# A change to a kernel

A Trainium2 kernel in Tile for eight cores. Each change is traced through the code before it is run; then its result is given, and at the end why.

## The inputs

From the reference program:

~~~python
D_MODEL = 1024
BATCH = 1
SEQ = 512
DEPTH = 2
GRID_W = 64
CTX_LEN = 256
MIX_WIDTH = D_MODEL
RET_WIDTH = MIX_WIDTH // 2
RET_HEADS = 8
RET_HEAD_DIM = RET_WIDTH // RET_HEADS
FOURIER_WIDTH = MIX_WIDTH // 4
FOURIER_GROUPS = 4
CONV_WIDTH = MIX_WIDTH // 4
CONV_GROUPS = 4
CHUNK = 128
ROPE_BASE = 10000.0
FFN_HIDDEN = ((8 * D_MODEL // 3 + 127) // 128) * 128
EPS = 1e-6
Q0 = 0
K0 = Q0 + RET_WIDTH
V0 = K0 + RET_WIDTH
G0 = V0 + RET_WIDTH
F0 = G0 + RET_WIDTH
CB0 = F0 + FOURIER_WIDTH
CC0 = CB0 + CONV_WIDTH
CH0 = CC0 + CONV_WIDTH
IN_WIDTH = CH0 + CONV_WIDTH
kernel_name = 'hybrid_retention_fourier_shortconv_dit'
_drawn_inputs = setup_float32
def setup_float32(seed: int = 0) -> dict:
    key = jax.random.key(0)
    ks = jax.random.split(key, 14)
    f32 = jnp.float32
    def nrm(k, shape, scale):
        return jax.random.normal(k, shape, f32) * scale
    base = np.log(2.0 ** (5.0 + np.arange(RET_HEADS)) - 1.0).astype(np.float32)
    return {
        'x': nrm(ks[0], (BATCH, SEQ, D_MODEL), 1.0),
        'c': nrm(ks[1], (BATCH, D_MODEL), 1.0),
        'ctx': nrm(ks[2], (BATCH, CTX_LEN, D_MODEL), 1.0),
        'c_ctx': nrm(ks[3], (D_MODEL,), 1.0),
        'w_mod': nrm(ks[4], (DEPTH, D_MODEL, 6 * D_MODEL), D_MODEL ** -0.5),
        'b_mod': nrm(ks[5], (DEPTH, 6 * D_MODEL), 0.02),
        'w_in': nrm(ks[6], (DEPTH, D_MODEL, IN_WIDTH), D_MODEL ** -0.5),
        'ret_decay_logit': jnp.asarray(base) + nrm(ks[7], (DEPTH, 2, RET_HEADS), 0.1),
        'mix_conv_w': nrm(ks[8], (DEPTH, 3, CONV_WIDTH), 3 ** -0.5),
        'w_out': nrm(ks[9], (DEPTH, MIX_WIDTH, D_MODEL), MIX_WIDTH ** -0.5),
        'ffn_w_up': nrm(ks[10], (DEPTH, D_MODEL, 2 * FFN_HIDDEN), D_MODEL ** -0.5),
        'ffn_conv_w': nrm(ks[11], (DEPTH, 3, 2 * FFN_HIDDEN), 3 ** -0.5),
        'ffn_w_down': nrm(ks[12], (DEPTH, FFN_HIDDEN, D_MODEL), FFN_HIDDEN ** -0.5),
        'final_norm_g': 1.0 + nrm(ks[13], (D_MODEL,), 0.05),
    }
def setup_float32(seed=0):
    import zlib
    import numpy as np
    out = dict(_drawn_inputs(seed))
    spreads = {}
    factors = {}
    for name, (base, spread) in spreads.items():
        noise = np.random.default_rng([zlib.crc32(name.encode()), seed]).standard_normal(out[name].shape)
        drawn = base * np.exp(spread * noise) if base else spread * noise
        out[name] = __import__('jax').numpy.asarray(drawn.astype(out[name].dtype))
    for name, factor in factors.items():
        out[name] = (out[name] * factor).astype(out[name].dtype)
    return out
def setup_inputs():
    return {k: jnp.asarray(v).astype(jnp.bfloat16) for k, v in setup_float32(0).items()}
~~~

## The kernel

This version passes the check below. Parts that the changes do not touch are left out, as marked.

~~~python
import numpy as np
import ml_dtypes
import concourse.bass as bass
from concourse import mybir
F32 = mybir.dt.float32
BF = mybir.dt.bfloat16
ALU = mybir.AluOpType
ACTF = mybir.ActivationFunctionType
AXES = ("core_a", "core_b", "hbm")
GROUPS = [list(range(8))]
EPS = 1e-6
HP = 352
PS = (128, 128, 96)
def input_shard_spec():
    return {
        "c": (None, AXES),
        "c_ctx": (AXES,),
        "w_mod": (None, AXES, None),
        "ret_decay_logit": (None, None, AXES),
        "mix_conv_w": (None, None, AXES),
        "ffn_w_down": (None, AXES, None),
    }
def _bf(a):
    return np.ascontiguousarray(a.astype(ml_dtypes.bfloat16))
def _tables():
    tau = np.arange(256)[:, None].astype(np.float64)
    s = np.arange(256)[None, :].astype(np.float64)
    ae = 2 * np.pi * tau * (2 * s) / 512
    ao = 2 * np.pi * tau * (2 * s + 1) / 512
    dft = np.stack([np.cos(ae), -np.sin(ae), np.cos(ao), -np.sin(ao)], axis=1)
    dft = dft.reshape(2, 128, 4, 256).transpose(1, 0, 2, 3)
    c = np.arange(64)[:, None].astype(np.float64)
    ch = np.zeros((8, 64, 64))
    for r in range(8):
        cp = (r % 2) * 32 + np.arange(32)[None, :]
        ch[r, :, :32] = np.cos(2 * np.pi * c * cp / 64) / 8
        ch[r, :, 32:] = np.sin(2 * np.pi * c * cp / 64) / 8
    t = np.arange(512)
    freq = 10000.0 ** (-np.arange(16) / 16.0)
    ang = np.concatenate([(t // 64)[:, None] * freq, (t % 64)[:, None] * freq], axis=1).T
    cos = np.tile(np.cos(ang), (4, 1))
    sin = np.concatenate([-np.sin(ang), np.sin(ang)] * 2, axis=0)
    rope = np.stack([cos, sin], axis=1)
    perm = np.zeros((128, 128))
    for m in range(128):
        b, d = divmod(m, 64)
        perm[b * 64 + (d + 32) % 64, m] = 1.0
    misc = np.concatenate([np.eye(128), perm], axis=1)
    return _bf(dft), _bf(ch), _bf(rope), _bf(misc)
def kernel(tc, ins, outs):
    nc = tc.nc
    out = outs[0]
    dft_np, ch_np, rope_np, misc_np = _tables()
    dft_d = nc.inline_tensor(dft_np, name="dft_tab")
    ch_d = nc.inline_tensor(ch_np, name="ch_tab")
    rope_d = nc.inline_tensor(rope_np, name="rope_tab")
    misc_d = nc.inline_tensor(misc_np, name="misc_tab")
    pid = nc.sync.partition_id()
    import contextlib
    from concourse.mybir import EngineType as ET
    with contextlib.ExitStack() as es:
        es.enter_context(tc.manual_schedule(engines={ET.PE, ET.DVE, ET.Activation, ET.SP}))
        W = es.enter_context(tc.sbuf_pool(name="w", bufs=1))
        X = es.enter_context(tc.sbuf_pool(name="xch", bufs=1))
        T = es.enter_context(tc.sbuf_pool(name="tmp", bufs=2))
        PM = es.enter_context(tc.psum_pool(name="pm", bufs=4))
        PA = es.enter_context(tc.psum_pool(name="pa", bufs=2))
        PT = es.enter_context(tc.psum_pool(name="pt", bufs=1))
        PJ = es.enter_context(tc.psum_pool(name="pj", bufs=1))
        dma = nc.sync.dma_start
        V = nc.vector
        misc = W.tile([128, 256], BF, name="misc")
        cc_raw = W.tile([128, 2], BF, name="cc_raw")
        xnat = W.tile([128, 1024], BF, name="xnat")
        wmc = {}
        def load_wm(l, c):
            t = X.tile([128, 2048], BF, name=f"wm{l}{c}", tag="wm", bufs=3)
            if l:
                V.memset(t[0:1, 0:1], 0.0)
            dma(out=t[:], in_=ins["w_mod"][l, :, c * 2048:(c + 1) * 2048])
            wmc[l, c] = t
        brow = W.tile([96, 128], BF, name="brow")
        dl = W.tile([128, 4], BF, name="dl")
        cwrow = W.tile([6, 2, HP], BF, name="cwrow")
        grow = W.tile([8, 128], BF, name="grow")
        mcw = W.tile([128, 6], BF, name="mcw")
        rope = W.tile([128, 2, 512], BF, name="rope")
        dft = W.tile([128, 2, 4, 256], BF, name="dft")
        chd = W.tile([64, 64], BF, name="chd")
        wi = [W.tile([128, 8, 224], BF, name=f"wi{l}") for l in range(2)]
        wv = [W.tile([128, 8, 192], BF, name=f"wv{l}") for l in range(2)]
        wf = [W.tile([128, 8, 64], BF, name=f"wf{l}") for l in range(2)]
        wo = [W.tile([128, 1024], BF, name=f"wo{l}") for l in range(2)]
        wu = [W.tile([128, 8, 2, HP], BF, name=f"wu{l}") for l in range(2)]
        wd = [W.tile([128, 3, 1024], BF, name=f"wd{l}") for l in range(2)]
        def load_wi(l, part):
            src = ins["w_in"][l].rearrange("(k p) n -> p k n", p=128)
            if part == 0:
                for (w_, o, n, base) in ((wi, 0, 64, 0), (wi, 64, 64, 512)):
                    dma(out=w_[l][:, :, o:o + n], in_=src[:, :, bass.ds(pid * 64 + base, n)])
                for (o, base) in ((192, 2304), (128, 2560), (160, 2816)):
                    dma(out=wi[l][:, :, o:o + 32], in_=src[:, :, bass.ds(pid * 32 + base, 32)])
                return
            if part == 1:
                dma(out=wf[l][:], in_=src[:, :, bass.ds((pid // 2) * 64 + 2048, 64)])
                return
            for (w_, o, n, base) in ((wv, 0, 64, 1024), (wv, 128, 64, 1536)):
                dma(out=w_[l][:, :, o:o + n], in_=src[:, :, bass.ds(pid * 64 + base, n)])
        def load_wo(l):
            dma(out=wo[l][0:64, :], in_=ins["w_out"][l, bass.ds(pid * 64, 64), :])
            dma(out=wo[l][96:128, :], in_=ins["w_out"][l, bass.ds(pid * 32 + 512, 32), :])
            dma(out=wo[l][64:96, :], in_=ins["w_out"][l, bass.ds(pid * 32 + 768, 32), :])
        def load_up(l, k):
            src = ins["ffn_w_up"][l].rearrange("(k p) n -> p k n", p=128)
            dma(out=wu[l][:, k:k + 4, 0, :], in_=src[:, k:k + 4, bass.ds(pid * HP, HP)])
            dma(out=wu[l][:, k:k + 4, 1, :], in_=src[:, k:k + 4, bass.ds(pid * HP + 2816, HP)])
        def load_down(l):
            for k in range(3):
                dma(out=wd[l][:PS[k], k, :], in_=ins["ffn_w_down"][l, 128 * k:128 * k + PS[k], :])
        nc.scalar.dma_start(out=cc_raw[:, 0:1], in_=ins["c"].rearrange("o p -> p o"))
        nc.scalar.dma_start(out=cc_raw[:, 1:2], in_=ins["c_ctx"].rearrange("(p o) -> p o", o=1))
        nc.scalar.dma_start(out=dl[:], in_=ins["ret_decay_logit"].rearrange("l d o -> o (l d)").broadcast_to([128, 4]))
        dma(out=xnat[0:32, :], in_=ins["ctx"][0, bass.ds(pid * 32, 32), :])
        dma(out=xnat[32:64, :], in_=ins["x"][0, bass.ds(pid * 32, 32), :])
        dma(out=xnat[64:96, :], in_=ins["x"][0, bass.ds(pid * 32 + 256, 32), :])
        load_wm(0, 0)
        dma(out=misc[:], in_=misc_d[:, :])
        dma(out=brow[:], in_=ins["b_mod"].rearrange("l (t c) -> (l t) c", c=128))
        dma(out=chd[:], in_=ch_d[bass.ds(pid, 1), :, :].rearrange("o a b -> (o a) b"))
        load_wi(0, 0)
        ident = misc[:, 0:128]
        perm = misc[:, 128:256]
        def ag(dst, src, pat, stream):
            with tc.collective(replica_groups=GROUPS, shared_outs=[dst], sems=1, stream=stream) as cc:
                (r,) = cc.sems
                inc = cc.remote_dma_broadcast_einops(dst, src, remote_sem=r, repeat=pat)
                cc.wait_inc(r, inc, acquire=[dst])
        def ag2(dst, src, stream):
            with tc.collective(replica_groups=GROUPS, shared_outs=[dst[:]], sems=1, stream=stream) as cc:
                (r,) = cc.sems
                inc = cc.remote_dma_broadcast_einops(dst[:], src, remote_sem=r, repeat="R (p f) c -> S (R p) f c",
                                                     sizes={"f": 2})
                cc.wait_inc(r, inc, acquire=[dst[:]])
        def a2a(dst, src, stream):
            with tc.collective(replica_groups=GROUPS, shared_outs=[dst], sems=1, stream=stream) as cc:
                (r,) = cc.sems
                inc = cc.remote_dma_broadcast_einops(dst, src, remote_sem=r, rearrange="R p S f -> S p R f")
                cc.wait_inc(r, inc, acquire=[dst])
        BN = "CAB"
        I32 = mybir.dt.int32
        C0, C1, C2 = 0.63541677, -0.04858394, 0.00166861
        SV = float(np.sqrt(C2 * 2.0 ** -64))
        QA = C1 * 2.0 ** -64 / SV
        QB = C0 * 2.0 ** -64
        pend = []
        def tick():
            if pend:
                pend.pop(0)()
        def drain():
            while pend:
                tick()
        def neg_rsqrt(src, n, rows=128):
            xe = T.tile([rows, n], F32, name="rq_x", tag=f"rq_x{n}")
            t = T.tile([rows, n], F32, name="rq_t", tag=f"rq_t{n}")
            w = T.tile([rows, n], F32, name="rq_w", tag=f"rq_w{n}")
            r = T.tile([rows, n], F32, name="rq_r", tag=f"rq_r{n}", bufs=3)
            V.tensor_scalar(out=xe[:], in0=src, scalar1=EPS, scalar2=None, op0=ALU.add)
            tick()
            V.tensor_scalar(out=t[:].bitcast(I32), in0=xe[:].bitcast(I32), scalar1=1, scalar2=-1,
                            op0=ALU.logical_shift_right, op1=ALU.bitwise_xor)
            tick()
            V.scalar_tensor_tensor(out=w[:], in0=t[:], scalar=2.0 ** -64, in1=t[:], op0=ALU.mult, op1=ALU.mult)
            tick()
            V.scalar_tensor_tensor(out=w[:], in0=w[:], scalar=SV * 2.0 ** -64, in1=xe[:], op0=ALU.mult, op1=ALU.mult)
            tick()
            V.scalar_tensor_tensor(out=w[:], in0=w[:], scalar=QA, in1=w[:], op0=ALU.add, op1=ALU.mult)
            tick()
            V.scalar_tensor_tensor(out=r[:], in0=w[:], scalar=QB, in1=t[:], op0=ALU.add, op1=ALU.mult)
            tick()
            return r
        epsb = W.tile([128, 1], F32, name="epsb")
        V.memset(epsb[:], EPS)
        def root_a(src, n, rows=128):
            r = T.tile([rows, n], F32, name="rt", tag=f"rt{n}", bufs=3)
            nc.scalar.activation(r[:], src, ACTF.Sqrt, bias=epsb[:rows])
            return r
        def root(src, n, rows=128):
            r = root_a(src, n, rows)
            V.reciprocal(r[:], r[:])
            return r
        def preload(f):
            nc.scalar.activation(dmy[:], lnb[:] if f == ACTF.Silu else epsb[:], f)
        ones = W.tile([128, 128], BF, name="ones")
        V.memset(ones[:], 1.0 / 1024)
        nid = W.tile([128, 128], F32, name="nid")
        lnb = W.tile([128, 1], F32, name="lnb")
        V.memset(lnb[:], float(np.log(0.125)))
        warm_ = W.tile([128, 512], BF, name="warm")
        V.memset(warm_[:], 0.0)
        dmy = W.tile([128, 1], F32, name="dmy")
        nc.scalar.activation(dmy[:], lnb[:], ACTF.Silu)
        cs = W.tile([128, 2], BF, name="cs")
        nc.scalar.activation(cs[:], cc_raw[:], ACTF.Silu)
        pj = PJ.tile([128, 512], F32, name="pj")
        def warm(n):
            for _ in range(n):
                nc.tensor.matmul(pj[:], lhsT=warm_[:, 0:128], rhs=warm_[:], start=True, stop=True)
        nb = W.tile([128, 96], F32, name="nb")
        mod = [W.tile([128, 48, 2], F32, name=f"mod{l}") for l in range(2)]
        mrc = {}
        def mods_send(l, t0, t1, stream):
            mods_go(l, t0, t1, stream, mods_mm(l, t0, t1))
        def mods_mm(l, t0, t1):
            n = t1 - t0
            if l:
                pm_ = PM.tile([128, n, 2], F32, name="pmod", tag="mm")
            else:
                pm_ = PT.tile([128, n, 2], F32, name="pmod", tag="pt")
            for j in range(n):
                nc.tensor.matmul(pm_[:, j, :], lhsT=wmc[l, (t0 + j) // 16][:, ((t0 + j) % 16) * 128:((t0 + j) % 16 + 1) * 128],
                                 rhs=cs[:], start=True, stop=True)
            return pm_
        def mods_go(l, t0, t1, stream, pm_):
            n = t1 - t0
            snd = X.tile([128, n * 2], F32, name=f"ms{l}_{t0}")
            rcv = X.tile([128, 8, n * 2], F32, name=f"mr{n}", tag="mr")
            V.tensor_copy(snd[:], pm_[:].rearrange("p a b -> p (a b)"))
            ag(rcv[:], snd[:], "R p f -> S p R f", stream)
            mrc[l, t0] = rcv
        def mods_recv(l, t0, t1):
            n = t1 - t0
            m = mod[l][:, t0:t1, :]
            V.tensor_reduce(out=m.rearrange("p a b -> p (a b)"), in_=mrc[l, t0][:].rearrange("p r f -> p f r"),
                            axis=mybir.AxisListType.X, op=ALU.add)
            V.tensor_tensor(out=m, in0=nb[:, l * 48 + t0:l * 48 + t1].unsqueeze(2).to_broadcast([128, n, 2]), in1=m,
                            op=ALU.subtract)
        NU = 896
        dif = X.tile([128, NU], F32, name="dif")
        nc.gpsimd.iota(dif[:], pattern=[[1, NU]], base=-384, channel_multiplier=-1,
                       allow_small_or_imprecise_dtypes=True)
        Gm = [W.tile([128, NU], BF, name=f"G{l}") for l in range(2)]
        Gc = [W.tile([128, 640], BF, name=f"Gc{l}") for l in range(2)]
        def mask_a(l):
            a = X.tile([128, NU], F32, name="ma", bufs=2)
            nc.scalar.activation(a[:], dif[:], ACTF.Copy, scale=ld[:, 2 * l:2 * l + 1])
            return a
        def mask_e(l):
            lf, nlb = ld[:, 2 * l:2 * l + 1], nl[:, 2 * l + 1:2 * l + 2]
            e1 = X.tile([128, 640], BF, name="e1")
            e2 = X.tile([128, 640], BF, name="e2")
            nc.scalar.activation(e1[:], dif[:, 0:640], ACTF.Exp, bias=eb_[:, 2 * l:2 * l + 1], scale=lf)
            nc.scalar.activation(e2[:], dif[:, 0:640], ACTF.Exp, bias=eb_[:, 2 * l + 1:2 * l + 2], scale=nlb)
            nc.gpsimd.tensor_tensor(out=Gc[l][:], in0=e1[:], in1=e2[:], op=ALU.add)
        def mask_min(l, a):
            V.scalar_tensor_tensor(out=a[:], in0=dif[:], scalar=nl[:, 2 * l + 1:2 * l + 2], in1=a[:],
                                   op0=ALU.mult, op1=ALU.min)
        def mask_fin(l, a):
            nc.scalar.activation(Gm[l][:], a[:], ACTF.Exp, bias=lnb[:])
            V.scalar_tensor_tensor(out=Gm[l][:, 384:512], in0=ident, scalar=0.125, in1=Gm[l][:, 384:512],
                                   op0=ALU.mult, op1=ALU.add)
        z = W.tile([128, 4], F32, name="dz")
        za = W.tile([128, 4], F32, name="dza")
        ld = W.tile([128, 4], F32, name="ld")
        V.tensor_scalar(out=z[:], in0=dl[:], scalar1=0.0, scalar2=None, op0=ALU.min)
        V.scalar_tensor_tensor(out=za[:], in0=z[:], scalar=2.0, in1=dl[:], op0=ALU.mult, op1=ALU.subtract)
        nl = W.tile([128, 4], F32, name="nl")
        eb_ = W.tile([128, 4], F32, name="eb_")
        def decay_scalars():
            V.tensor_tensor(out=ld[:], in0=z[:], in1=za[:], op=ALU.subtract)
            V.tensor_scalar(out=nl[:], in0=ld[:], scalar1=-1.0, scalar2=None, op0=ALU.mult)
            for l in range(2):
                V.tensor_scalar(out=eb_[:, 2 * l:2 * l + 1], in0=ld[:, 2 * l:2 * l + 1], scalar1=512.0,
                                scalar2=lnb[:], op0=ALU.mult, op1=ALU.add)
                V.tensor_scalar(out=eb_[:, 2 * l + 1:2 * l + 2], in0=ld[:, 2 * l + 1:2 * l + 2], scalar1=256.0,
                                scalar2=lnb[:], op0=ALU.mult, op1=ALU.add)
        sqn = T.tile([96, 1024], BF, name="sqn", tag="xh", bufs=2)
        msn = T.tile([96, 1], F32, name="msn", bufs=1)
        preload(ACTF.Exp)
        nc.scalar.activation(sqn[:], xnat[0:96, :], ACTF.Square, scale=1.0 / 32, accum_out=msn[:])
        nc.scalar.activation(za[:], za[:], ACTF.Exp)
        nc.scalar.activation(za[:], za[:], ACTF.Ln, bias=1.0)
        preload(ACTF.Exp)
        rn = neg_rsqrt(msn[:], 1, 96)
        xh = T.tile([96, 1024], BF, name="xh", tag="xh", bufs=2)
        V.tensor_scalar(out=xh[:], in0=xnat[0:96, :], scalar1=rn[:], scalar2=None, op0=ALU.mult)
        mods_send(0, 0, 16, "M")
        decay_scalars()
        def bt(ap):
            return ap.unsqueeze(2).to_broadcast([128, 8, 32])
        def bk(ap):
            return ap.unsqueeze(1).to_broadcast([128, 8, 32])
        ptx = PM.tile([128, 8, 96], BF, name="ptx", tag="mm")
        for k in range(8):
            nc.tensor.transpose(ptx[:, k, :], xh[:, k * 128:(k + 1) * 128], ident[0:96, 0:96])
        xg = [None] * 3
        def send_x(b):
            hs = X.tile([128, 8, 32], BF, name=f"hs{b}")
            if b == 1:
                nc.scalar.copy(hs[:], ptx[:, :, 32 * b:32 * b + 32])
            else:
                V.tensor_copy(hs[:], ptx[:, :, 32 * b:32 * b + 32])
            hb = X.tile([128, 8, 8, 32], BF, name=f"h{b}")
            ag(hb[:], hs[:], "R p a b -> S p R a b", BN[b])
            xg[b] = hb
        send_x(0)
        V.memset(wf[0][0:1, 0, 0:1], 0.0)
        load_wi(0, 1)
        load_wi(0, 2)
        dma(out=mcw[0:32, :], in_=ins["mix_conv_w"].rearrange("l t c -> c (l t)"))
        send_x(1)
        xall = W.tile([128, 3, 8, 32], F32, name="xall")
        xr = [xall[:, b] for b in range(3)]
        xrp = {}
        def load_xr_pe():
            p = PM.tile([128, 8, 96], BF, name="ptr", tag="mm")
            for k in range(8):
                nc.tensor.transpose(p[:, k, :], xnat[0:96, k * 128:(k + 1) * 128], ident[0:96, 0:96])
            xrp[0] = p
        def load_xr_out():
            V.tensor_copy(xall[:].rearrange("p b k t -> p k b t"), xrp[0][:].rearrange("p k (b t) -> p k b t", b=3))
        pb = PT.tile([128, 96], BF, name="pb", tag="pt")
# ... lines 322 to 331 left out
        def prep_wi_t(l):
            p1 = (PA if l else PM).tile([64, 8, 128], BF, name="pwf", tag="pa" if l else "mm")
            for k in range(8):
                nc.tensor.transpose(p1[:, k, :], wf[l][:, k, :], ident)
            return p1
        def prep_wi_a(l):
            prep_wi_c(l, prep_wi_t(l))
        def prep_wi_c(l, p1):
            wfT = T.tile([64, 8, 128], BF, name="wfT", tag="xh", bufs=2)
            V.tensor_copy(wfT[:], p1[:])
            wfT_[l] = wfT
        def prep_wi_b(l):
            p2 = PM.tile([128, 8, 64], F32, name="mm", tag="mm")
            for k in range(8):
                nc.tensor.matmul(p2[:, k, :], lhsT=wfT_[l][:, k, :], rhs=chd[:], start=True, stop=True)
            nc.scalar.copy(wv[l][:, :, 64:128], p2[:])
        hbuf = {}
        psh = W.tile([128, 8, 2], F32, name="psh")
        def modulate(b, na=0, np_=0):
            s = 0 if b > 0 else 1
            hm = X.tile([128, 8, 256], BF, name=f"hm{b}", tag=f"rc{b}")
            for k in range(8):
# ... lines 354 to 357 left out
                else:
                    eng = nc.gpsimd if k >= 8 - na - np_ else V
                    eng.tensor_scalar(out=o_, in0=xg[b][:, :, k, :], scalar1=sc_, scalar2=mod[0][:, k, s:s + 1],
                                      op0=ALU.mult, op1=ALU.subtract)
            hbuf[b] = hm[:].rearrange("p k t -> p k t")
        def gate(ap, after=None):
            if after is None:
                V.memset(ap, 0.0)
            else:
                V.tensor_copy(ap, after)
        def loads0():
            gate(rope[0:1, 0, 0:1])
            dma(out=rope[:], in_=rope_d[:, :, :])
            load_wm(0, 1)
            load_wm(0, 2)
            cwsrc = ins["ffn_conv_w"].rearrange("l t c -> (l t) c")
            dma(out=cwrow[:, 0, :], in_=cwsrc[:, bass.ds(pid * HP, HP)])
            dma(out=cwrow[:, 1, :], in_=cwsrc[:, bass.ds(pid * HP + 2816, HP)])
            dma(out=dft[:], in_=dft_d[:, :, :, :])
            load_wo(0)
        def loads0_ffn():
            gate(wu[0][0:1, 0, 0, 0:1])
            load_up(0, 0)
            load_up(0, 4)
            for h in range(3):
                load_wm(1, h)
            load_wi(1, 1)
        mcwf = W.tile([128, 6], F32, name="mcwf")
        dg = W.tile([128, 6, 32], BF, name="dg")
        def prep_dg():
            nc.gpsimd.tensor_copy(mcwf[0:32, :], mcw[0:32, :])
            for j in range(6):
                nc.gpsimd.tensor_scalar(out=dg[0:32, j, :], in0=ident[0:32, 0:32], scalar1=mcwf[0:32, j:j + 1],
                                        scalar2=None, op0=ALU.mult)
        rbuf, upre = {}, {}
        racc = {}
        def red_pre(b):
            ps = PA.tile([128, 8, 32], F32, name="psum_r", tag="pa")
            nc.tensor.matmul(ps[:].rearrange("p a b -> p (a b)"), lhsT=nid[:], rhs=xr[b].rearrange("p a b -> p (a b)"),
                             start=True, stop=False)
            racc[b] = ps
        def red_sum(b):
            pre = b in racc
            ps = racc.pop(b) if pre else PA.tile([128, 8, 32], F32, name="psum_r", tag="pa")
            for r in range(8):
                nc.tensor.matmul(ps[:].rearrange("p a b -> p (a b)"), lhsT=ident, rhs=rbuf[b][:, r, :],
                                 start=(r == 0 and not pre), stop=(r == 7))
            return ps, pre
        def red(b, mod_sc):
            red_fin(b, mod_sc, red_sum(b))
        def red_fin(b, mod_sc, acc):
            s = 0 if b > 0 else 1
            ps, pre = acc
            sq = T.tile([128, 8, 32], BF, name="sq", bufs=3)
            u = T.tile([128, 8, 32], F32, name="upre", bufs=3)
            if pre:
                nc.scalar.activation(sq[:], ps[:], ACTF.Square)
                V.tensor_tensor(out=u[:], in0=ps[:], in1=bt(mod_sc(s)), op=ALU.mult)
                upre[b] = (sq, u, ps)
                return
            V.tensor_tensor(out=xr[b], in0=xr[b], in1=ps[:], op=ALU.subtract)
            nc.scalar.activation(sq[:], xr[b], ACTF.Square)
            nc.gpsimd.tensor_tensor(out=u[:], in0=xr[b], in1=bt(mod_sc(s)), op=ALU.mult)
            upre[b] = (sq, u, None)
        def sc_of(l, which):
            o = 24 * which + 8
            return lambda s: mod[l][:, o:o + 8, s]
        def nrm(b, l, which, fill=None):
            s = 0 if b > 0 else 1
            sq, u, acc = upre[b]
            ps = PT.tile([128, 32], F32, name="pn", tag="pt")
# ... lines 429 to 436 left out
            hs = X.tile([128, 32, 8] if which == 0 else [128, 8, 32], BF, name=f"hs{b}")
            h1 = T.tile([128, 8, 32], F32, name="h1")
# ... lines 439 to 445 left out
            if which == 0:
                hb = X.tile([128, 8, 32, 8], BF, name=f"h{b}")
                hbuf[b] = hb[:].rearrange("p r t k -> p k (r t)")
            else:
                hb = X.tile([128, 8, 8, 32], BF, name=f"h{b}")
                hbuf[b] = hb[:].rearrange("p r k t -> p k r t")
            ag(hb[:], hs[:], "R p a b -> S p R a b", BN[b])
        def proj_evac(b, l, goff, snd, ps, d, on_dve):
            s = 0 if b > 0 else 1
            if on_dve:
                V.tensor_tensor(out=snd[:, :, d:d + 2, :].rearrange("p s d t -> p d s t"),
                                in0=ps[:].rearrange("p d (s t) -> p d s t", s=8),
                                in1=mod[l][:, goff + d:goff + d + 2, s].unsqueeze(2).unsqueeze(3)
                                .to_broadcast([128, 2, 8, 32]), op=ALU.mult)
            else:
                for i in range(2):
                    nc.scalar.activation(snd[:, :, d + i, :], ps[:, i, :].rearrange("p (s t) -> p s t", s=8),
                                         ACTF.Copy, scale=mod[l][:, goff + d + i, s:s + 1])
        def proj_end(b, snd):
            rc = X.tile([128, 8, 256], BF, name=f"rc{b}")
            a2a(rc[:], snd[:].rearrange("p s d t -> p s (d t)"), BN[b])
            rbuf[b] = rc
        def proj_send(b, l, goff, lhs_fn, rhs_fn, nk, mid=None):
            snd = X.tile([128, 8, 8, 32], BF, name=f"sd{b}")
            pss = []
            for k in range(nk):
                for d in range(0, 8, 2):
                    if k == 0:
                        pss.append(PM.tile([128, 2, 256], F32, name="mm", tag="mm"))
# ... lines 475 to 483 left out
        NB = (256, 512)
        qT = [W.tile([64, n], BF, name=f"qT{i}") for i, n in enumerate(NB)]
        kT = W.tile([64, 768], BF, name="kT")
        vf = W.tile([128, 6, 192], BF, name="vf")
        sg = W.tile([128, 6, 64], BF, name="sg")
        ccb = W.tile([96, 768], BF, name="ccb")
        zp = [W.tile([32, n + 2], BF, name=f"zp{i}") for i, n in enumerate(NB)]
        for i, n in enumerate(NB):
            nc.gpsimd.memset(zp[i][:, 0:1], 0.0)
            nc.gpsimd.memset(zp[i][:, n + 1:n + 2], 0.0)
        y = [W.tile([128, n], BF, name=f"y{i}") for i, n in enumerate(NB)]
        def hk(b, k):
            return hbuf[b][:, k]
        qk_ = {}
        def inproj_q(b, l, kv_only=False):
            ps = PM.tile([128, 256], F32, name="mm", tag="mm")
            for k in range(8):
                nc.tensor.matmul(ps[:], lhsT=wi[l][:, k, 0:128], rhs=hk(b, k), start=(k == 0), stop=(k == 7))
            if b == 0:
                if not kv_only:
                    nc.scalar.copy(qT[0][:, :], ps[0:64, :])
                nc.scalar.copy(kT[:, 0:256], ps[64:128, :])
                return None
            qk = T.tile([128, 256], BF, name="qk")
            nc.scalar.copy(qk[:], ps[:])
            return qk
        def inproj_a(b, l, kv_only=False, mid=None, post=None):
            c0 = 256 * b
# ... lines 512 to 515 left out
            if not kv_only:
                pc = PM.tile([96, 256], F32, name="mm", tag="mm")
# ... lines 518 to 521 left out
            if b > 0:
                pr = PA.tile([128, 256], F32, name="prope", tag="pa")
                nc.tensor.matmul(pr[:], lhsT=perm, rhs=qk[:], start=True, stop=True)
                ra = T.tile([128, 256], BF, name="ra")
                rb = T.tile([128, 256], BF, name="rb")
# ... lines 527 to 536 left out
        def inproj_b(b, l, kv_only=False, mid=None):
            nv = 64 if kv_only else 192
            pv = PM.tile([128, 2, 192], F32, name="mm", tag="mm")
            for j in range(2):
                if j and mid:
                    mid()
                for k in range(8):
                    nc.tensor.matmul(pv[:, j, 0:nv], lhsT=hbuf[b][:, k, 128 * j:128 * j + 128], rhs=wv[l][:, k, 0:nv],
                                     start=(k == 0), stop=(k == 7))
            V.tensor_copy(vf[:, 2 * b:2 * b + 2, 0:nv], pv[:, :, 0:nv])
        def inproj(b, l, kv_only=False):
            inproj_a(b, l, kv_only)
            inproj_b(b, l, kv_only)
        def gates(i):
            t0, nt = ((0, 2), (2, 4))[i]
            nc.scalar.activation(sg[:, t0:t0 + nt, :], vf[:, t0:t0 + nt, 128:192], ACTF.Silu)
        sts = {}
        def score(i, l, j, how="dve"):
            n = NB[i]
            ps = PM.tile([128, n], F32, name="mm", tag="mm")
# ... lines 557 to 562 left out
            st = T.tile([128, n], BF, name="st", tag=f"st{i}", bufs=6 if i else 2)
            if how == "dve":
                V.tensor_tensor(out=st[:], in0=ps[:], in1=g, op=ALU.mult)
            else:
                sr = T.tile([128, n], BF, name="sr", bufs=3)
                nc.scalar.copy(sr[:], ps[:])
                (nc.gpsimd if how == "pool" else V).tensor_tensor(out=st[:], in0=sr[:], in1=g, op=ALU.mult)
            sts[i, j] = st
        po_, pg_, rr_ = {}, {}, {}
        def ov(i, tiles, first, last, halves=(0, 2)):
            for t0 in halves[:NB[i] // 256]:
                if first:
                    po_[i, t0] = PA.tile([128, 2, 64], F32, name="po", tag="pa")
                po = po_[i, t0]
                for jj, j in enumerate(tiles):
                    for t in range(2):
                        nc.tensor.matmul(po[:, t, :], lhsT=sts[i, j][:, 128 * (t0 + t):128 * (t0 + t) + 128],
                                         rhs=vf[:, j, 0:64], start=(first and jj == 0 and t == 0),
                                         stop=(last and jj == len(tiles) - 1 and t == 1))
        def head_sq(i, t0):
            osq = T.tile([128, 2, 64], F32, name="osq")
            nc.scalar.activation(osq[:], po_[i, t0][:], ACTF.Square, scale=0.125)
            ms = T.tile([128, 2], F32, name="ms", bufs=3)
            V.tensor_reduce(out=ms[:], in_=osq[:], axis=mybir.AxisListType.X, op=ALU.add)
            return ms
        def head_mul(i, t0, rr):
            g0 = t0 if i == 0 else t0 + 2
            pg = T.tile([128, 2, 64], BF, name="pg")
            V.tensor_tensor(out=pg[:], in0=po_[i, t0][:], in1=sg[:, g0:g0 + 2, :], op=ALU.mult)
            V.reciprocal(rr[:], rr[:])
            yn = T.tile([128, 2, 64], BF, name="yn", bufs=3)
            for t in range(2):
                V.tensor_scalar(out=yn[:, t, :], in0=pg[:, t, :], scalar1=rr[:, t:t + 1], scalar2=None, op0=ALU.mult)
            rr_[i, t0] = yn
        def head_norm(i, t0=0):
            ms = head_sq(i, t0)
            head_mul(i, t0, root_a(ms[:], 2))
        def head_out(i, t0=0):
            py = PM.tile([64, 2, 128], BF, name="mm", tag="mm")
            for t in range(2):
                nc.tensor.transpose(py[:, t, :], rr_[i, t0][:, t, :], ident)
            nc.scalar.mul(y[i][0:64, 128 * t0:128 * t0 + 256], py[:].rearrange("p a b -> p (a b)"), 1.0)
        def mconv(i, l):
            n = NB[i]
            c0 = 0 if i == 0 else 256
            pc = PM.tile([128, n], F32, name="mm", tag="mm")
            for t in range(3):
                nc.tensor.matmul(pc[64:96, :], lhsT=dg[0:32, 3 * l + t, :], rhs=zp[i][:, t:t + n],
                                 start=(t == 0), stop=(t == 2), tile_position=(0, 64))
            return pc
        def mconv_out(i, pc):
            n = NB[i]
            c0 = 0 if i == 0 else 256
            V.tensor_tensor(out=y[i][64:96, :], in0=pc[64:96, :], in1=ccb[64:96, c0:c0 + n], op=ALU.mult)
        fs_ = {}
        def four_prep():
            fs = T.tile([128, 2, 2, 64], BF, name="fs", bufs=1)
            V.tensor_tensor(out=fs[:, 0], in0=vf[:, 2:4, 64:128], in1=vf[:, 4:6, 64:128], op=ALU.add)
            V.tensor_tensor(out=fs[:, 1], in0=vf[:, 2:4, 64:128], in1=vf[:, 4:6, 64:128], op=ALU.subtract)
            fs_[0] = fs
        def four(i):
            if i == 0:
                pf = PT.tile([128, 256], F32, name="pf", tag="pt")
# ... lines 626 to 630 left out
            else:
                fs = fs_[0]
                pf = PT.tile([128, 2, 256], F32, name="pf", tag="pt")
# ... lines 634 to 640 left out
        def four_out():
            nc.scalar.mul(y[1][96:128, :].rearrange("p (s e) -> p e s", e=2), fs_[1][96:128, :, :], 512.0 ** -0.5)
        wsnd = {}
        def wout(b, l, ds=(0, 2, 4, 6), engs=(0, 1, 0, 1)):
            i, z0 = (0, 0) if b == 0 else (1, 256 * (b - 1))
            if ds[0] == 0:
                wsnd[b] = X.tile([128, 8, 8, 32], BF, name=f"sd{b}")
            for d, e in zip(ds, engs):
                ps = PM.tile([128, 2, 256], F32, name="mm", tag="mm")
                for j in range(2):
                    nc.tensor.matmul(ps[:, j, :], lhsT=wo[l][:, (d + j) * 128:(d + j) * 128 + 128],
                                     rhs=y[i][:, z0:z0 + 256], start=True, stop=True)
                proj_evac(b, l, 16, wsnd[b], ps, d, e)
            if ds[-1] == 6:
                proj_end(b, wsnd[b])
# ... lines 656 to 680 left out
        cw = W.tile([128, 3, 2, 6], F32, name="cw")
        dcv = W.tile([128, 2, 3, 3, 128], BF, name="dcv")
        def prep_dcv(l):
            for p in range(1 if l else 0, 3):
                for t in range(3):
                    V.tensor_scalar(out=dcv[:PS[p], l, p, t, 0:PS[p]], in0=ident[:PS[p], :PS[p]],
                                    scalar1=cw[:PS[p], p, 1, 3 * l + t:3 * l + t + 1], scalar2=None, op0=ALU.mult)
        def prep_cw():
            pc = PT.tile([128, 3, 2, 6], BF, name="pcw", tag="pt")
            for k in range(3):
                for v in range(2):
                    nc.tensor.transpose(pc[:PS[k], k, v, :], cwrow[:, v, 128 * k:128 * k + PS[k]], ident[0:6, 0:6])
            V.tensor_copy(cw[:, 0:2], pc[:, 0:2])
            V.tensor_copy(cw[:96, 2], pc[:96, 2])
        ub = [W.tile([128, 3, 2, n + 2], BF, name=f"ub{i}") for i, n in enumerate(NB)]
        for i, n in enumerate(NB):
            nc.gpsimd.memset(ub[i][:, :, :, 0:1], 0.0)
            nc.gpsimd.memset(ub[i][:, :, :, n + 1:n + 2], 0.0)
        aT = [W.tile([128, 3, n], BF, name=f"aT{i}") for i, n in enumerate(NB)]
        def up(b, l, p, mid=None):
            i, z0 = (0, 0) if b == 0 else (1, 256 * (b - 1))
            m = PS[p]
            ps = PM.tile([128, 2, 256], F32, name="mm", tag="mm")
            for v in range(2):
                if v and mid:
                    mid()
                for k in range(8):
                    nc.tensor.matmul(ps[:m, v, :], lhsT=wu[l][:, k, v, 128 * p:128 * p + m], rhs=hk(b, k),
                                     start=(k == 0), stop=(k == 7))
            nc.scalar.copy(ub[i][:m, p, :, 1 + z0:1 + z0 + 256], ps[:m])
        cvs = {}
        def fconv_mid(b, l, p, on_pe):
            i = 0 if b == 0 else 1
            t0, t1 = ((0, 256), (0, 255), (255, 512))[b]
            m = PS[p]
            cv = T.tile([128, 2, 258], BF, name="cv", bufs=3)
            for v in ((0,) if on_pe else (1, 0)):
                nc.scalar.activation(cv[:m, v, 0:t1 - t0], ub[i][:m, p, v, t0 + 1:t1 + 1], ACTF.Copy,
                                     scale=cw[:m, p, v, 3 * l + 1:3 * l + 2])
            cvs[b, p] = (cv, on_pe)
        def fconv(b, l, p):
# ... lines 722 to 726 left out
            sl = T.tile([128, 258], BF, name="sl")
            if on_pe:
                pg = PA.tile([128, 257], F32, name="pgc", tag="pa")
# ... lines 730 to 732 left out
            def tap(t, v):
                V.scalar_tensor_tensor(out=cv[:m, v, 0:n], in0=ub[i][:m, p, v, t0 + t:t1 + t],
                                       scalar=cw[:m, p, v, 3 * l + t:3 * l + t + 1], in1=cv[:m, v, 0:n],
                                       op0=ALU.mult, op1=ALU.add)
            def fin():
                nc.scalar.activation(sl[:m, 0:n], pg[:m, 0:n] if on_pe else cv[:m, 1, 0:n], ACTF.Silu)
                V.tensor_tensor(out=aT[i][:m, p, t0:t1], in0=cv[:m, 0, 0:n], in1=sl[:m, 0:n], op=ALU.mult)
            return [lambda t=t, v=v: tap(t, v) for v in ((0,) if on_pe else (1, 0)) for t in (0, 2)] + [fin]
        def fconv_all(b, l, p):
            for f in fconv(b, l, p):
                f()
        def down(b, l, mid=None):
            i, z0 = (0, 0) if b == 0 else (1, 256 * (b - 1))
            proj_send(b, l, 40, lambda k, d: wd[l][:PS[k], k, d * 128:d * 128 + 128],
                      lambda k: aT[i][:PS[k], k, z0:z0 + 256], 3, mid)
        mods_recv(0, 0, 16)
        V.tensor_scalar(out=psh[:], in0=mod[0][:, 0:8, :], scalar1=-1.0, scalar2=None, op0=ALU.mult)
        load_xr_pe()
        load_xr_out()
        warm(5)
        modulate(0, 2)
        loads0()
        modulate(1, 2)
        inproj_a(0, 0, post=lambda: prep_wi_a(0))
        modulate(2, 3)
        inproj_a(1, 0, mid=lambda: prep_wi_b(0))
        a1 = mask_a(1)
        mask_e(1)
        prep_dg()
        inproj_b(0, 0)
        mask_min(0, a0)
        mask_min(1, a1)
        inproj_b(1, 0)
        mods_send(0, 16, 48, "M")
        loads0_ffn()
        mask_fin(0, a0)
        mask_fin(1, a1)
        inproj_a(2, 0)
        inproj_b(2, 0)
        preload(ACTF.Silu)
        four_prep()
        score(1, 0, 2, "pool")
        score(1, 0, 3)
        score(1, 0, 4, "pool")
        score(1, 0, 5)
        score(1, 0, 0, "act")
        score(1, 0, 1)
        mods_recv(0, 16, 48)
        gates(1)
        gates(0)
        preload(ACTF.Sqrt)
        four(1)
        finish_mix(0, (2, 3, 5, 1, 0, 4), True)
        red(1, sc_of(0, 1))
        ov(0, (0, 1), True, True)
        ctx = {}
        def fill_mix():
            ctx["ms"] = head_sq(0, 0)
            ctx["rr"] = root_a(ctx["ms"][:], 2)
        nrm(1, 0, 1, fill_mix)
        gate(wv[1][0:1, 0, 0:1])
        load_wi(1, 2)
        gate(wd[0][0:1, 0, 0:1])
        load_down(0)
        head_mul(0, 0, ctx["rr"])
        warm(3)
        pmod1 = mods_mm(1, 0, 48)
        mods_go(1, 0, 48, "M", pmod1)
        prep_cw()
        head_out(0)
        acc2 = red_sum(2)
        wout(0, 0, engs=(1, 0, 1, 0))
        red_fin(2, sc_of(0, 1), acc2)
        def ffn_chain(units, l, pe_units, hooks=None):
            prev = None
            for n_, u in enumerate(units):
                up(u[0], l, u[1])
                first = prev not in pe_units
                if first:
                    fconv_mid(u[0], l, u[1], u in pe_units)
                if prev:
                    pend.extend(fconv(prev[0], l, prev[1]))
                prev = u
                for f in (hooks or {}).get(n_, ()):
                    f()
                drain()
                if not first:
                    fconv_mid(u[0], l, u[1], u in pe_units)
            def last():
                fconv_all(prev[0], l, prev[1])
            return last
        def loads1_c():
            gate(wu[1][0:1, 0, 0, 0:1], ub[1][0:1, 0, 0, 1:2])
            load_up(1, 0)
            load_up(1, 4)
        def loads1_b():
            gate(wi[1][0:1, 0, 0:1])
            load_wi(1, 0)
            load_wo(1)
        def loads1_d():
            gate(wd[1][0:1, 0, 0:1])
            load_down(1)
            dma(out=grow[:], in_=ins["final_norm_g"].rearrange("(t c) -> t c", c=128))
        AB = [(b, p) for b in (1, 2) for p in range(3)]
        last = ffn_chain(AB + [(0, 0)], 0, ((1, 2), (2, 1), (2, 2)), {
            0: (lambda: mods_recv(1, 0, 48), lambda: prep_dcv(0), lambda: nrm(2, 0, 1), lambda: preload(ACTF.Silu),
                lambda: prep_wi_a(1)),
            1: (loads1_c, lambda: red(0, sc_of(0, 1)), lambda: prep_wi_b(1)),
            2: (lambda: nrm(0, 0, 1),), 3: (loads1_b,), 4: (loads1_d,)})
        down(1, 0)
        last()
        down(2, 0)
        red(1, sc_of(1, 0))
        up(0, 0, 1, lambda: nrm(1, 1, 0))
        fconv_mid(0, 0, 1, True)
        red(2, sc_of(1, 0))
        pend.extend(fconv(0, 0, 1))
        up(0, 0, 2, lambda: nrm(2, 1, 0))
        drain()
        fconv_mid(0, 0, 2, True)
        qk_[1] = inproj_q(1, 1)
        fconv_all(0, 0, 2)
        preload(ACTF.Sqrt)
        down(0, 0)
        prep_dcv(1)
        inproj_a(1, 1)
        inproj_b(1, 1)
        red(0, sc_of(1, 0))
        inproj_a(2, 1, mid=lambda: (nrm(0, 1, 0), preload(ACTF.Silu)))
        inproj_b(2, 1)
        four_prep()
        score(1, 1, 2, "pool")
        score(1, 1, 4)
        score(1, 1, 3, "pool")
        score(1, 1, 5)
        gates(1)
        preload(ACTF.Sqrt)
        inproj_a(0, 1, kv_only=True)
        inproj_b(0, 1, kv_only=True)
        score(1, 1, 0)
        score(1, 1, 1, "act")
        four(1)
        ov(1, (4, 5, 2, 3), True, False)
        finish_mix(1, (0, 1), False)
        red(1, sc_of(1, 1))
        warm(1)
        nrm(1, 1, 1)
        warm(2)
        red(2, sc_of(1, 1))
        warm(3)
        nrm(2, 1, 1)
        preload(ACTF.Silu)
        warm(3)
        gT = W.tile([128, 2, 8], F32, name="gT")
        pgt = PT.tile([128, 8], BF, name="pg", tag="pt")
        nc.tensor.transpose(pgt[:], grow[:], ident[0:8, 0:8])
        for i in range(2):
            V.tensor_scalar(out=gT[:, i], in0=pgt[:], scalar1=2.0 * i - 1, scalar2=None, op0=ALU.mult)
        last = ffn_chain(AB, 1, ((2, 1), (2, 2)))
        def tail_conv():
            last()
            preload(ACTF.Sqrt)
        down(1, 1, tail_conv)
        down(2, 1)
        def red_out(b, halves=None):
            sq = T.tile([128, 8, 32], BF, name="sq", bufs=3)
            u = T.tile([128, 8, 32], BF, name="uo")
            def bh(h):
                return gT[:, 0, 4 * h:4 * h + 4].unsqueeze(2).to_broadcast([128, 4, 32])
            if halves:
                for h in range(2):
                    sl_ = slice(4 * h, 4 * h + 4)
                    for r in range(8):
                        nc.tensor.matmul(halves[h][:].rearrange("p a b -> p (a b)"), lhsT=ident,
                                         rhs=rbuf[b][:, r, 128 * h:128 * h + 128], start=False, stop=(r == 7))
                    nc.scalar.activation(sq[:, sl_], halves[h][:], ACTF.Square)
                    V.tensor_tensor(out=u[:, sl_], in0=halves[h][:], in1=bh(h), op=ALU.mult)
                return sq, u
            ps, pre = red_sum(b)
            src = xr[b]
            V.tensor_tensor(out=src, in0=src, in1=ps[:], op=ALU.subtract)
            nc.scalar.activation(sq[:], src, ACTF.Square)
            V.tensor_tensor(out=u[:], in0=src, in1=bt(gT[:, 1]), op=ALU.mult)
            return sq, u
        def stat_out(b, sq, u):
            ps = PT.tile([32, 1], F32, name="pn", tag="pt")
            for k in range(8):
                nc.tensor.matmul(ps[:], lhsT=sq[:, k, :], rhs=ones[:, 0:1], start=(k == 0), stop=(k == 7))
            pfs = []
            for h in range(2):
                pf = PM.tile([32, 4, 128], BF, name="pfo", tag="mm")
                for k in range(4):
                    nc.tensor.transpose(pf[:, k, :], u[:, 4 * h + k, :], ident)
                pfs.append(pf)
            rs = root(ps[:], 1, 32)
            return pfs, rs
        so, frs = {}, {}
        hp = None
        for b in (1, 2):
            so[b] = red_out(b, hp)
            if b == 1:
                hp = []
                for h in range(2):
                    ps = PM.tile([128, 4, 32], F32, name="psum_h", tag="mm")
                    nc.tensor.matmul(ps[:].rearrange("p a b -> p (a b)"), lhsT=nid[:],
                                     rhs=xr[2][:, 4 * h:4 * h + 4].rearrange("p a b -> p (a b)"), start=True, stop=False)
                    hp.append(ps)
            pfs, rs = stat_out(b, *so[b])
            r0 = 256 * (b - 1)
            fn = X.tile([32, 1024], BF, name=f"fn{b}", tag=f"sd{b}")
            V.tensor_scalar(out=fn[:, 0:512], in0=pfs[0][:].rearrange("p a b -> p (a b)"), scalar1=rs[:], scalar2=None,
                            op0=ALU.mult)
            nc.scalar.activation(fn[:, 512:1024], pfs[1][:].rearrange("p a b -> p (a b)"), ACTF.Copy, scale=rs[:])
            fr = X.tile([128, 2, 1024], BF, name=f"fr{b}", tag="wm", bufs=3)
            ag2(fr, fn[:], BN[b])
            frs[b] = fr
        V.tensor_copy(frs[1][0:1, 0, 0:1], frs[1][0:1, 0, 0:1])
        for b in (1, 2):
            r0 = 256 * (b - 1)
            dma(out=out[0, r0:r0 + 256, :].rearrange("(p f) d -> p f d", f=2), in_=frs[b][:])
~~~

## The check

Each version is built for the chip and then run in the instruction-level simulator with its race detector on. The run must end, and the outputs must be finite and agree with the reference within bounds. A version can fail by a data race, a semaphore race, a deadlock, NaN or inf, wrong values, a read of memory that it has not written, or a refusal by the build. The simulator fills memory that was never written with NaN and refuses most reads of bytes that still belong to an earlier tile. Tile gives a tile its slot at its first write; tiles of one tag take their slots in the order in which the code first writes them, while other ready work may be reordered; a deadlock over slots is found when the kernel is built.

## Change 1, to the kernel above

~~~diff
--- before.py
+++ after.py
@@ -2,6 +2,7 @@
 import ml_dtypes
 import concourse.bass as bass
 from concourse import mybir
+from concourse.libnrt import PhysicalAddress, get_dma_mask_from_physical, logical_to_physical_core_id
 F32 = mybir.dt.float32
 BF = mybir.dt.bfloat16
 ALU = mybir.AluOpType
@@ -135,12 +136,21 @@
                 (r,) = cc.sems
                 inc = cc.remote_dma_broadcast_einops(dst, src, remote_sem=r, repeat=pat)
                 cc.wait_inc(r, inc, acquire=[dst])
-        def ag2(dst, src, stream):
+        def route(logical, node, rank):
+            ps = logical_to_physical_core_id(logical, node)
+            pd = logical_to_physical_core_id(logical - logical % 8 + rank, node)
+            return PhysicalAddress.from_phys(pd, node_id=node), get_dma_mask_from_physical(ps, pd)
+        def gather0(dst, src, stream):
             with tc.collective(replica_groups=GROUPS, shared_outs=[dst[:]], sems=1, stream=stream) as cc:
                 (r,) = cc.sems
-                inc = cc.remote_dma_broadcast_einops(dst[:], src, remote_sem=r, repeat="R (p f) c -> S (R p) f c",
-                                                     sizes={"f": 2})
-                cc.wait_inc(r, inc, acquire=[dst[:]])
+                for arm in tc.SwitchCoreId([mybir.EngineType.Pool], n=256):
+                    me = arm.logical % 8
+                    pa, mask = route(arm.logical, arm.node_id_4, 0)
+                    cc.remote_dma(dst[32 * (me % 4):32 * (me % 4) + 32, me // 4, :], src, remote_sem=r, pid=pa.pnc,
+                                  routing_id=pa.rid, dma_engine_mask=mask)
+                    if me == 0:
+                        total = sum(bin(route(arm.logical + k, arm.node_id_4, 0)[1]).count("1") for k in range(8))
+                        cc.wait_inc(r, total, acquire=[dst[:]])
         def a2a(dst, src, stream):
             with tc.collective(replica_groups=GROUPS, shared_outs=[dst], sems=1, stream=stream) as cc:
                 (r,) = cc.sems
@@ -944,9 +954,9 @@
                             op0=ALU.mult)
             nc.scalar.activation(fn[:, 512:1024], pfs[1][:].rearrange("p a b -> p (a b)"), ACTF.Copy, scale=rs[:])
             fr = X.tile([128, 2, 1024], BF, name=f"fr{b}", tag="wm", bufs=3)
-            ag2(fr, fn[:], BN[b])
+            gather0(fr, fn[:], BN[b])
             frs[b] = fr
         V.tensor_copy(frs[1][0:1, 0, 0:1], frs[1][0:1, 0, 0:1])
         for b in (1, 2):
             r0 = 256 * (b - 1)
-            dma(out=out[0, r0:r0 + 256, :].rearrange("(p f) d -> p f d", f=2), in_=frs[b][:])
+            dma(out=out[0, r0:r0 + 256, :].rearrange("(f p) d -> p f d", f=2), in_=frs[b][:])
~~~

### Trace

1. The diff, hunk by hunk.
 - Import: three names from `concourse.libnrt`. No buffer is touched.
 - `ag2` is removed. `route` and `gather0` replace it: one semaphore, a Pool switch over 256 core ids, one `cc.remote_dma` per core to rank 0, and `cc.wait_inc` only under `me == 0`.
 - Call: `gather0(fr, fn[:], BN[b])`. Tiles `fr1` and `fr2` (tag `wm`, bufs=3) and streams "A" and "B" stay as they were.
 - Output: the view changes from `(p f) d` to `(f p) d`.

2. Which tokens does each core hold in `fn`? The load is `xnat[32:64] <- x[pid*32 ...]` for b=1 and `pid*32+256` for b=2. Row p of `fn` on rank r is therefore token r0 + 32r + p. Its shape is [32, 1024] BF, and both halves are written, by `V.tensor_scalar` into 0:512 and by `nc.scalar.activation` into 512:1024.

3. Placement on rank 0, `dst[32 * (me % 4):32 * (me % 4) + 32, me // 4, :]`:
 - me=0: partitions 0..31, f=0.
 - me=3: partitions 96..127, f=0.
 - me=4: partitions 0..31, f=1.
 - me=7: partitions 96..127, f=1.
 Eight disjoint blocks cover all 128 x 2 rows. With `(f p)`, token = 128f + p. For me=5, p=2 this gives f=1, partition 34, token 162 = 32*5 + 2. The changed view and the changed placement agree, and the shapes match at [32, 1024]. On rank 0 the values come out right.

4. Does the old `(p f)` order survive anywhere? The output `dma` is the only consumer of the whole tile, and it was changed. The other reader, `V.tensor_copy(frs[1][0:1, 0, 0:1], frs[1][0:1, 0, 0:1])`, copies one element onto itself and does not depend on the order.

5. Does the semaphore count on rank 0 fit? Each sender passes `dma_engine_mask=mask` from `route(..., 0)`. The waiter sums the popcounts of the same masks for ranks 0..7, taken as `arm.logical + k`; with me=0, `arm.logical` is a multiple of 8, so these are the same eight cores. The count is consistent if each engine in the mask posts one increment. The Trainium skill's page on DMA says that each participating engine's last descriptor posts a strongly ordered +1 and that only the full count means all data landed, which matches this sum. How `remote_dma` treats any remainder is not printed. Each call of `gather0` opens its own collective with its own `r`, on stream "A" for b=1 and "B" for b=2, so the two halves do not fill one another's count.

6. Can a sender hit rank 0's `fr` while its slot still holds a weight tile? The tag `wm` has three slots and was used by `wm00`, `wm01`, `wm02`, `wm10`, `wm11`, `wm12`. The last readers are the matmuls of `mods_mm(1, 0, 48)`, long before the tail. `fr1` and `fr2` take slots 0 and 1 after `wm10` and `wm11`. `shared_outs=[dst[:]]` still declares the destination to the collective, as it did in `ag2`, so the peers' readiness remains covered by that declaration.

7. Is `fn` overwritten while a send is in flight? `fn1` and `fn2` use tags `sd1` and `sd2`, and no later tile takes those tags. Nothing printed rewrites the source. That closes here.

8. What arrives in `fr` on ranks 1 to 7? In `ag2` the pattern was `"R (p f) c -> S (R p) f c"`: every source R went to every destination S, so each core received 8 blocks of 32 rows and waited for them. In `gather0` the destination is `route(arm.logical, arm.node_id_4, 0)`, with rank 0 fixed. Taking me=3: it issues one transfer of 32 rows to rank 0's partitions 96..127 and leaves the arm. Nobody sends to rank 3, and `if me == 0` skips its wait. Its own `fr1` receives no byte. The same holds for me=7, and for `fr2`.

9. Do ranks 1 to 7 read that tile? Yes: the code after the loop stands outside any core switch. `V.tensor_copy(frs[1][0:1, 0, 0:1], ...)` runs on every core and reads partition 0, f=0, element 0 of `fr1`. Then `dma(out=out[0, r0:r0 + 256, :]..., in_=frs[b][:])` runs twice on every core and reads all 128 x 2 x 1024 elements of `fr1` and of `fr2`. `outs[0]` is a per-core tensor, written whole by each core.

10. What do those bytes hold? The slots were last written by the loads of `wm10` and `wm11`, that is `w_mod` data for layer 1. The bytes are thus not raw memory; they were written under an earlier tile's name and no instruction on ranks 1 to 7 wrote them under `fr1` or `fr2`. The check's rule is that most reads of bytes that still belong to an earlier tile are refused. Does the declaration `shared_outs=[dst[:]]` count as a write? It lets the tile take its slot and orders the readers when the program is built, but it moves no data, and `acquire=[dst[:]]` executes only in the arm with me=0. No line fills the tile on the other ranks.

11. Is the failure dependent on timing? Neither the DVE copy nor the SP stores depend on who arrives first; on ranks 1 to 7 no earlier writer exists. Those cores do not hang either, since they skip the wait. Rank 0 does wait for eight senders, all of which issue.

12. Legality of the rest: `tc.SwitchCoreId([Pool], n=256)` places the sends on Pool, with SBUF operands at both ends. No PSUM is touched by the new operands, and SBUF tile sizes do not grow. Whether the builder accepts the hand-given `pid`, `routing_id` and mask is not visible; nothing printed contradicts it. The partly omitted helpers do not touch `fr`.

13. Weighing. Rank 0 looks right in placement, count and output view. On ranks 1 to 7 the first fault met is the DVE self-copy of `fr1` element 0, followed by the two output stores. These reads are certain on every schedule and take bytes belonging to earlier `wm` tiles. Should such reads be tolerated, the other ranks' outputs would hold weights, or would not matter if only rank 0 were compared; that is the remaining chance. The forecast is a refused read of memory still holding another tile's data.

Verdict before the run: it reads memory that it has not written, or goes out of bounds (chance of passing: 27 in 100).

### Result

The version read memory that it had not written, or went out of bounds.

~~~text
concourse.bass_interp.WorkerFailure: Worker process crashed during simulation: 2 (exit code 1), 3 (exit code 1), 4 (exit code 1), 5 (exit code 1), 6 (exit code 1), 7 (exit code 1), 8 (exit code 1)
Worker 2 raised RuntimeError: Attempt to read data for sbuf tensor fr1_2244 (id: 276) accessed memory that's potentially conflicting with
- wm10_546 (line 78, id: 102)
(The other workers' errors are in this exception's `raised`, and on stderr.)
~~~

## Why change 1 failed

Another version passed the same check. Against the failing version:

~~~diff
--- before.py
+++ after.py
@@ -898,6 +898,9 @@
         nc.tensor.transpose(pgt[:], grow[:], ident[0:8, 0:8])
         for i in range(2):
             V.tensor_scalar(out=gT[:, i], in0=pgt[:], scalar1=2.0 * i - 1, scalar2=None, op0=ALU.mult)
+        frs = {b: X.tile([128, 2, 1024], BF, name=f"fr{b}", tag="wm", bufs=3) for b in (1, 2)}
+        for b in (1, 2):
+            nc.gpsimd.memset(frs[b][:], 0.0)
         last = ffn_chain(AB, 1, ((2, 1), (2, 2)))
         def tail_conv():
             last()
@@ -936,7 +939,7 @@
                 pfs.append(pf)
             rs = root(ps[:], 1, 32)
             return pfs, rs
-        so, frs = {}, {}
+        so = {}
         hp = None
         for b in (1, 2):
             so[b] = red_out(b, hp)
@@ -953,9 +956,8 @@
             V.tensor_scalar(out=fn[:, 0:512], in0=pfs[0][:].rearrange("p a b -> p (a b)"), scalar1=rs[:], scalar2=None,
                             op0=ALU.mult)
             nc.scalar.activation(fn[:, 512:1024], pfs[1][:].rearrange("p a b -> p (a b)"), ACTF.Copy, scale=rs[:])
-            fr = X.tile([128, 2, 1024], BF, name=f"fr{b}", tag="wm", bufs=3)
+            fr = frs[b]
             gather0(fr, fn[:], BN[b])
-            frs[b] = fr
         V.tensor_copy(frs[1][0:1, 0, 0:1], frs[1][0:1, 0, 0:1])
         for b in (1, 2):
             r0 = 256 * (b - 1)
~~~

On ranks 1 to 7 `fr1` is read, yet nothing fills it. `route(arm.logical, arm.node_id_4, 0)` fixes rank 0 as every send's destination, where `ag2` pushed to every S. Yet `V.tensor_copy(frs[1][0:1, 0, 0:1], ...)` and both output stores run on all cores. `cc.wait_inc` writes no data, and only the arm `me == 0` announces a total; the join pads the other arms, so their readers after it are released rather than held.

Tag `wm` has three slots. Its seventh tile, `fr1`, follows `wm00` to `wm02` and `wm10` to `wm12` and lands on the slot of `wm10`, the tile that the message names. Seven workers crashed, 2 to 8, which fits every rank but 0. The reader is likely the DVE self-copy. The deciding rule is the check's: most reads of bytes that still belong to an earlier tile are refused. In the first kernel, `ag2` delivered all rows to every core.

The repair creates both tiles earlier and zeroes them with `nc.gpsimd.memset(frs[b][:], 0.0)`; `fr = frs[b]` reuses them. Ranks 1 to 7 still receive nothing and now write zeros, so it silences the check. Rank 0's result is unaffected either way. By the code a chip would only copy stale finite `w_mod` bytes to the other ranks' outputs; not run.

The trace in hindsight. The forecast was right. Steps 8 to 10 decided it: fixed destination, readers on every core, bytes last written as `wm10`. Step 6's slot count (seventh tile on `wm10`'s slot) is confirmed by the message.

False: step 10, "`acquire=[dst[:]]` executes only in the arm with me=0", since `cc.wait_inc`, as called here, executes nothing itself. Step 8, "`if me == 0` skips its wait", and step 11, "since they skip the wait": the join pads the other seven arms to the largest total.

Step 10's answer on `shared_outs` and step 9's per-core `outs[0]` were guesses. The result settles that the declaration does not count as a write. The passing version settles step 5's count and step 12's routing operands in the simulator. It also still writes ranks 1 to 7 outputs without gathered data, the doubt of step 13.

To carry over. When a gather to all cores becomes a gather to one, check every later read of the destination tile on the cores that no longer receive: a declared wait or `shared_outs` writes no bytes there.
